# Two-layer hybrid trunk: feed-forward, pooled, recurrent and attention mixing, cross attention

A Trainium2 kernel in Tile, and a series of changes to it. Each change is traced through the code, then its result is given.

Each of the two layers runs `ffn`, `mixer`, `cross` and a second `ffn` over a transposed residual held as eight `[128, 512]` tiles in `self.x`. The weights stream as an ordered list of chunks: the SP queue loads `raw`, ScalarE and VectorE split it into float32r `hi` and `lo` tiles, and `mm3` adds three TensorE products of those parts in PSUM. Activations take 74 rotating slots of tag `s`, PSUM has eight one-bank slots, and constants and parameters stay in pool `cp`. Attention is cut into steps that `tick` issues inside and between projections; the self-attention scores add a forget-gate running sum, which a selector matmul takes from the rows of `ch`. Tile derives the waits from the tile accesses, and slot reuse in each tag is what bounds how far loads and splits run ahead.

## The inputs

The reference program's inputs, by name, type and shape:

~~~text
x: float32 [1, 512, 1024]
mem: float32 [1, 256, 1024]
g_ffn1: float32 [2, 1024]
w_ffn1_in: float32 [2, 1024, 5632]
w_ffn1_out: float32 [2, 2816, 1024]
g_mix: float32 [2, 1024]
w_in: float32 [2, 1024, 7176]
b_f: float32 [2, 8]
b_gate: float32 [2, 3072]
w_pool: float32 [2, 4, 128, 128]
pool_scale: float32 [2, 512]
w_up_a: float32 [2, 512, 1024]
conv_w: float32 [2, 4, 1024]
conv_b: float32 [2, 1024]
w_rg_a: float32 [2, 8, 128, 128]
b_rg_a: float32 [2, 1024]
w_rg_x: float32 [2, 8, 128, 128]
b_rg_x: float32 [2, 1024]
lru_lambda: float32 [2, 1024]
w_up_b: float32 [2, 1024, 1024]
w_up_c: float32 [2, 512, 1024]
w_o: float32 [2, 1024, 1024]
g_cross: float32 [2, 1024]
g_mem: float32 [2, 1024]
w_xq: float32 [2, 1024, 1024]
w_xkv: float32 [2, 1024, 2048]
w_xo: float32 [2, 1024, 1024]
g_ffn2: float32 [2, 1024]
w_ffn2_in: float32 [2, 1024, 5632]
w_ffn2_out: float32 [2, 2816, 1024]
g_final: float32 [1024]
~~~

## The kernel

This version passes the check below.

~~~python
import math
from contextlib import ExitStack
import numpy as np
import concourse.bass as bass
import concourse.tile as tile
from concourse import mybir
F32 = mybir.dt.float32
F32R = mybir.dt.float32r
AF = mybir.ActivationFunctionType
ALU = mybir.AluOpType
AX = mybir.AxisListType
P = 128
D = 1024
S = 512
L = 2
KD = D // P
DFF = 2816
KF = DFF // P
NM = 256
EPS = 1e-6
N_HEADS = 8
WINDOWS = (2, 4, 8, 16)
NEG = -1e30
C_XA, C_XB, C_GB, C_Q, C_K, C_V, C_FL, C_G = 0, 512, 1536, 2560, 3072, 3584, 4096, 4104
PCOLS = {}
_n = 0
for _name, _w in (
    ("g_ffn1", 8), ("g_mix", 8), ("g_cross", 8), ("g_mem", 8), ("g_ffn2", 8),
    ("pool_scale", 4), ("conv_w", 32), ("conv_b", 8), ("b_f", 1),
    ("b_gate", 24), ("b_rg_a", 8), ("b_rg_x", 8), ("lru_lambda", 8),
):
    PCOLS[_name] = _n
    _n += _w
NPL = _n
NPAR = L * NPL + KD
K_ID, K_MASK, K_ONES, K_FIX, K_SEL = 0, 128, 256, 384, 448
NCONST = 448 + 8 * P
FF_SPLIT = ((0, 8), (8, 16), (16, 22))
def chunk_order():
    out = []
    for l in range(L):
        def ffn(f):
            for j in range(KF):
                out.append((("a", l, f, j), f"w_ffn{f}_in", ((l * KF + j) * 2) * D, D))
                out.append((("b", l, f, j), f"w_ffn{f}_in", ((l * KF + j) * 2 + 1) * D, D))
            for m in range(KD):
                for c, (k0, k1) in enumerate(FF_SPLIT):
                    out.append((("o", l, f, m, c), f"w_ffn{f}_out",
                                ((l * KD + m) * KF + k0) * P, (k1 - k0) * P))
        def win(kind, i):
            base = {"xa": 0, "xb": 4, "gb": 12, "q": 20, "k": 24, "fl": 28, "gA": 29, "gB": 37, "gC": 45}
            out.append(((kind, l, i), "w_in", (l * 53 + base[kind] + i) * D, D))
        def up(kind, i, kt):
            out.append(((kind, l, i), kind, (l * KD + i) * kt * P, kt * P))
        ffn(1)
        for c in range(4):
            out.append((("v", l, c), "w_v", (l * 4 + c) * D, D))
        win("fl", 0)
        for p in range(4):
            win("k", p)
            win("q", p)
            win("xa", p)
        win("gA", 0)
        win("gA", 1)
        out.append((("wpool", l), "w_pool", l * 512, 512))
        up("w_up_a", 0, 4)
        up("w_up_a", 1, 4)
        for m in range(2, KD):
            win("gA", m)
            up("w_up_a", m, 4)
        for m in range(KD):
            win("xb", m)
            win("gb", m)
            win("gC", m)
            out.append((("rg", l, m), "w_rg", (l * KD + m) * 256, 256))
            up("w_up_c", m, 4)
        win("gB", 0)
        win("gB", 1)
        win("gB", 2)
        for m in range(KD):
            up("w_up_b", m, 8)
            if m + 3 < KD:
                win("gB", m + 3)
        for m in range(KD):
            up("w_o", m, 8)
        for m in range(KD):
            up("w_xk", m, 8)
        for c in range(8):
            out.append((("w_xv", l, c), "w_xv", (l * 8 + c) * D, D))
        for m in range(KD):
            up("w_xq", m, 8)
        for m in range(KD):
            up("w_xo", m, 8)
        ffn(2)
    return out
WEIGHTS = ("w_ffn1_in", "w_ffn1_out", "w_v", "w_in", "w_pool", "w_up_a", "w_rg", "w_up_c",
           "w_up_b", "w_o", "w_xk", "w_xv", "w_xq", "w_xo", "w_ffn2_in", "w_ffn2_out")
class Trunk:
    LEAD_DMA = 3
    LEAD_SPLIT = 2
    SLOTS = 74
    def __init__(self, ctx, tc, t):
        self.tc = tc
        self.nc = tc.nc
        self.t = t
        self.cp = ctx.enter_context(tc.tile_pool(name="cp", bufs=1))
        self.wp = ctx.enter_context(tc.tile_pool(name="wp", bufs=3))
        self.sp = ctx.enter_context(tc.tile_pool(name="sp", bufs=self.SLOTS))
        self.st = ctx.enter_context(tc.tile_pool(name="st", bufs=8))
        self.pp = ctx.enter_context(tc.tile_pool(name="pp", bufs=8, space=bass.MemoryType.PSUM))
        self.uid = 0
        self.chunks = chunk_order()
        self.n_dma = 0
        self.n_split = 0
        self.n_used = 0
        self.raw = {}
        self.split = {}
        self.steps = []
    def nm(self, s):
        self.uid += 1
        return f"{s}_{self.uid}"
    def slot(self, s="s", dt=F32):
        return self.sp.tile([P, S], dt, tag="s", name=self.nm(s))
    def slotr(self, s="r"):
        return self.slot(s, F32R)
    def psum(self, s="ps"):
        return self.pp.tile([P, S], F32, tag="ps", name=self.nm(s))
    def small(self, n=4):
        return self.st.tile([P, n], F32, tag="sm", name=self.nm("sm"))
    def fill(self, upto_dma, upto_split):
        nc = self.nc
        n = len(self.chunks)
        while self.n_dma < min(n, max(upto_dma, upto_split)):
            key, src, c0, w = self.chunks[self.n_dma]
            raw = self.wp.tile([P, w], F32, tag="raw", name=self.nm("raw"), bufs=4)
            nc.sync.dma_start(raw, self.t[src][:, c0:c0 + w])
            self.raw[self.n_dma] = raw
            self.n_dma += 1
        while self.n_split < min(n, upto_split):
            key, src, c0, w = self.chunks[self.n_split]
            raw = self.raw.pop(self.n_split)
            hi = self.wp.tile([P, w], F32R, tag="hi", name=self.nm("hi"), bufs=3)
            lo = self.wp.tile([P, w], F32R, tag="lo", name=self.nm("lo"), bufs=3)
            nc.scalar.activation(hi, raw, AF.Copy)
            nc.vector.tensor_sub(lo, raw, hi)
            self.split[self.n_split] = (hi, lo)
            self.n_split += 1
    def W(self, *key):
        i = self.n_used
        assert self.chunks[i][0] == key, (self.chunks[i][0], key)
        self.fill(i + 1 + self.LEAD_DMA, i + self.LEAD_SPLIT)
        self.fill(0, i + 1)
        self.n_used += 1
        return self.split.pop(i)
    def mm3(self, out, lh, ll, rh, rl, start, stop):
        mm = self.nc.tensor.matmul
        mm(out, lh, rh, start=start, stop=False)
        mm(out, lh, rl, start=False, stop=False)
        mm(out, ll, rh, start=False, stop=stop)
    def hilo(self, src, rows=None):
        hi, lo = self.slotr("h"), self.slotr("l")
        self.nc.scalar.activation(hi, src, AF.Copy)
        self.nc.vector.tensor_sub(lo, src, hi)
        return hi, lo
    def hilo_scaled(self, src, scale):
        hi, lo = self.slotr("h"), self.slotr("l")
        f = AF.Copy if isinstance(scale, float) else AF.Identity
        self.nc.scalar.activation(hi, src, f, scale=scale)
        self.nc.vector.scalar_tensor_tensor(lo, src, scale, hi, ALU.mult, ALU.subtract)
        return hi, lo
    def kt_mm(self, ps, w, rhs, k0, k1, kn, tick=True):
        wh, wl = w
        for k in range(k0, k1):
            self.mm3(ps, wh[:, k * P:(k + 1) * P], wl[:, k * P:(k + 1) * P], rhs[k][0], rhs[k][1],
                     k == 0, k == kn - 1)
            if tick and k == kn // 2 - 1 and kn == 8:
                self.tick()
    def proj(self, key, rhs, kn=KD):
        w = self.W(*key)
        ps = self.psum()
        self.kt_mm(ps, w, rhs, 0, kn, kn)
        self.tick()
        return ps
    def proj_group(self, keys, rhs, kn=KD, late=1):
        ws = [self.W(*k) for k in keys]
        pss = [self.psum() for _ in keys]
        for ps, w in zip(pss, ws):
            self.kt_mm(ps, w, rhs, 0, kn - late, kn, tick=False)
        for ps, w in zip(pss, ws):
            self.kt_mm(ps, w, rhs, kn - late, kn, kn, tick=False)
        return pss
    def tick(self):
        if self.steps:
            self.steps.pop(0)()
    def drain_steps(self):
        while self.steps:
            self.tick()
    def norm_part(self, k, gcol):
        nc = self.nc
        x = self.x[k]
        self.u[k] = self.hilo_scaled(x, self.par[:, gcol + k:gcol + k + 1])
        self.square_part(k)
    def square_part(self, k):
        nc = self.nc
        x = self.x[k]
        if k == 0:
            self.acc = self.slot("acc")
            nc.scalar.activation(self.acc, x, AF.Square)
        else:
            sq = self.slot("sq")
            nc.scalar.activation(sq, x, AF.Square)
            nc.gpsimd.tensor_add(self.acc, self.acc, sq)
    def rstd(self, acc, n, out=None):
        nc = self.nc
        ps = self.psum("stat")
        nc.tensor.matmul(ps[:, :n], self.ones, acc[:, :n], start=True, stop=True)
        r = out if out is not None else self.slot("r")
        sd = self.slot("sd")
        nc.scalar.activation(sd[:, :n], ps[:, :n], AF.Sqrt, bias=self.eps, scale=1.0 / D)
        nc.vector.reciprocal(r[:, :n], sd[:, :n])
        return r
    def setup(self):
        nc = self.nc
        cp = self.cp
        t = self.t
        self.par = cp.tile([P, NPAR], F32, tag="par", name="par")
        nc.scalar.dma_start(self.par, t["par"])
        self.x = []
        for k in range(KD):
            xk = self.slot("x")
            (nc.scalar if k % 2 else nc.sync).dma_start(xk, t["x"][k * P:(k + 1) * P, :])
            self.x.append(xk)
        self.u = [None] * KD
        cst = cp.tile([P, K_SEL], F32, tag="cst", name="cst")
        nc.scalar.dma_start(cst, t["const"][:, :K_SEL])
        self.ident = cst[:, K_ID:K_ID + P]
        self.ones = cst[:, K_ONES:K_ONES + P]
        self.fix = cst[:, K_FIX:K_FIX + 64]
        self.eps = cp.tile([P, 1], F32, tag="eps", name="eps")
        nc.vector.memset(self.eps, EPS)
        for k in range(KD):
            self.norm_part(k, PCOLS["g_ffn1"])
        self.idr = cp.tile([P, P], F32R, tag="idr", name="idr")
        self.maskr = cp.tile([P, P], F32R, tag="maskr", name="maskr")
        self.selr = cp.tile([P, 8 * P], F32R, tag="selr", name="selr")
        nc.scalar.activation(self.idr, self.ident, AF.Copy)
        nc.scalar.activation(self.maskr, cst[:, K_MASK:K_MASK + P], AF.Copy)
        for i in range(2):
            sl = self.slot("sel")
            nc.scalar.dma_start(sl, t["const"][:, K_SEL + i * 512:K_SEL + (i + 1) * 512])
            nc.scalar.activation(self.selr[:, i * 512:(i + 1) * 512], sl, AF.Copy)
        self.xp = []
        for i in range(2):
            xp = cp.tile([P, 16 + S], F32, tag=f"xp{i}", name=f"xp{i}")
            nc.gpsimd.memset(xp[:, :16], 0.0)
            self.xp.append(xp)
        self.xt = []
        for i in range(2):
            xt = cp.tile([P, 16 + S], F32, tag=f"xt{i}", name=f"xt{i}")
            self.xt.append(xt)
        self.n_xp = 0
        self.params()
        self.mem_rstd()
    def pcol(self, name, l, i=0, n=1):
        c = l * NPL + PCOLS[name] + i
        return self.par[:, c:c + n]
    def params(self):
        nc = self.nc
        V = nc.vector
        cp = self.cp
        self.hb = cp.tile([P, L, 40], F32, tag="hb", name="hb")
        lam = cp.tile([P, L * 8], F32, tag="lam", name="lam")
        for l in range(L):
            V.tensor_scalar(self.hb[:, l, :], self.pcol("b_gate", l, 0, 40), 0.5, None, ALU.mult)
            V.tensor_copy(lam[:, l * 8:(l + 1) * 8], self.pcol("lru_lambda", l, 0, 8))
        n = L * 8
        y = cp.tile([P, n], F32, tag="spy", name="spy")
        s = cp.tile([P, n], F32, tag="sps", name="sps")
        s2 = cp.tile([P, n], F32, tag="sps2", name="sps2")
        h = cp.tile([P, n], F32, tag="sph", name="sph")
        nc.scalar.activation(y, lam, AF.Abs)
        nc.scalar.activation(y, y, AF.Exp, scale=-1.0)
        V.tensor_scalar(s, y, 2.0, None, ALU.add)
        V.reciprocal(s, s)
        V.tensor_mul(s, s, y)
        V.tensor_mul(s2, s, s)
        V.tensor_scalar(h, s2, 1.0 / 17.0, None, ALU.mult)
        for d in (15.0, 13.0, 11.0, 9.0, 7.0, 5.0, 3.0):
            V.scalar_tensor_tensor(h, h, 1.0 / d, s2, ALU.add, ALU.mult)
        V.scalar_tensor_tensor(h, h, 1.0, s, ALU.add, ALU.mult)
        V.tensor_scalar(lam, lam, -1.0, 0.0, ALU.mult, ALU.max)
        V.scalar_tensor_tensor(h, h, 2.0, lam, ALU.mult, ALU.add)
        self.p4 = cp.tile([P, n], F32, tag="p4", name="p4")
        self.n4 = cp.tile([P, n], F32, tag="n4", name="n4")
        V.tensor_scalar(self.p4, h, 4.0, None, ALU.mult)
        V.tensor_scalar(self.n4, h, -4.0, None, ALU.mult)
    def mem_load(self):
        out = []
        for c in range(4):
            m = self.slot("mem")
            for j in range(2):
                k = 2 * c + j
                self.nc.sync.dma_start(m[:, j * NM:(j + 1) * NM], self.t["mem"][k * P:(k + 1) * P, :])
            out.append(m)
        return out
    def mem_rstd(self):
        nc = self.nc
        mem = self.mem_load()
        acc = None
        for c in range(4):
            sq = self.slot("sq")
            nc.scalar.activation(sq, mem[c], AF.Square)
            if acc is None:
                acc = sq
            else:
                nc.gpsimd.tensor_add(acc, acc, sq)
        nc.gpsimd.tensor_add(acc[:, :NM], acc[:, :NM], acc[:, NM:])
        self.mem_acc = acc
    def ffn(self, l, f, g_next):
        nc = self.nc
        V = nc.vector
        u = self.u
        pss = self.proj_group([("a", l, f, 0), ("b", l, f, 0)], u)
        r = self.rstd(self.acc, S)
        if l == 0 and f == 1:
            self.r_mem = self.cp.tile([P, NM], F32, tag="rmem", name="rmem")
            self.rstd(self.mem_acc, NM, out=self.r_mem)
        g = []
        for j in range(KF):
            if j:
                psa = self.proj(("a", l, f, j), u)
            else:
                psa = pss[0]
            a = self.slot("fa")
            V.tensor_mul(a, psa, r)
            nc.scalar.activation(a, a, AF.Silu)
            if j:
                psb = self.proj(("b", l, f, j), u)
            else:
                psb = pss[1]
            b = self.slot("fb")
            V.tensor_mul(b, psb, r)
            V.tensor_mul(b, b, a)
            g.append(self.hilo(b))
        for m in range(KD):
            ps = self.psum()
            for c, (k0, k1) in enumerate(FF_SPLIT):
                wh, wl = self.W("o", l, f, m, c)
                for k in range(k0, k1):
                    o = (k - k0) * P
                    self.mm3(ps, wh[:, o:o + P], wl[:, o:o + P], g[k][0], g[k][1], k == 0, k == KF - 1)
            V.scalar_tensor_tensor(self.x[m], ps, 0.5, self.x[m], ALU.mult, ALU.add)
            g_next(m)
    def next_xp(self):
        self.n_xp += 1
        return self.xp[self.n_xp % 2]
    def mixer(self, l):
        nc = self.nc
        V = nc.vector
        A = nc.scalar
        mm = nc.tensor.matmul
        u = self.u
        psv = [self.psum("v") for _ in range(4)]
        for c in range(4):
            wh, wl = self.W("v", l, c)
            for kk in range(2):
                k = 2 * c + kk
                mh, ml = wh[:, kk * S:(kk + 1) * S], wl[:, kk * S:(kk + 1) * S]
                for b in range(4):
                    uh, ul = u[k][0][:, b * P:(b + 1) * P], u[k][1][:, b * P:(b + 1) * P]
                    mm(psv[b], uh, mh, start=(k == 0), stop=False)
                    mm(psv[b], uh, ml, start=False, stop=False)
                    mm(psv[b], ul, mh, start=False, stop=(k == KD - 1))
        r = self.rstd(self.acc, S)
        ps = self.proj(("fl", l, 0), u)
        z, e, ch = self.slot("z"), self.slot("e"), self.slotr("ch")
        V.tensor_mul(z, ps, r)
        V.tensor_scalar(z, z, self.pcol("b_f", l), None, ALU.add)
        A.activation(e, z, AF.Abs)
        A.activation(e, e, AF.Exp, scale=-1.0)
        A.activation(e, e, AF.Ln, bias=1.0)
        V.tensor_scalar(z, z, 0.0, None, ALU.min)
        V.tensor_sub(z, e, z)
        V.memset(e, 1.0)
        V.tensor_tensor_scan(z, e, z, 0.0, ALU.mult, ALU.add)
        V.tensor_copy(ch, z)
        V.tensor_sub(ch[32:64], z[32:64], ch[32:64])
        V.tensor_sub(ch[96:], z[96:], ch[96:])
        heads = {}
        Oh = []
        vparts = []
        def k_evac(ps):
            kf = self.slot("kf")
            V.tensor_mul(kf, ps, r)
            return self.hilo(kf)
        def q_evac(ps):
            qf = self.slot("qf")
            V.scalar_tensor_tensor(qf, ps, 0.125, r, ALU.mult, ALU.mult)
            return self.hilo(qf)
        def v_evac():
            pt = self.psum("rt")
            for b in range(4):
                nc.tensor.transpose(pt[:, b * P:(b + 1) * P], r[:, b * P:(b + 1) * P], self.ident)
            rt = self.small()
            V.tensor_copy(rt, pt.rearrange("p (b c) -> p b c", b=4)[:, :, 0])
            for b in range(4):
                vparts.append(self.hilo_scaled(psv[b], rt[:, b:b + 1]))
        probs = {}
        ptr = {}
        pso = {}
        def score(h, i):
            (qh, ql), (kh, kl) = heads[h // 2]
            e = (h % 2) * 64
            w = (i + 1) * P
            ps = self.psum("sc")
            qs = slice(i * P, (i + 1) * P)
            mm(ps[:, :w], self.selr[e:e + 64, h * P:(h + 1) * P], ch[e:e + 64, :w], start=True, stop=False)
            mm(ps[:, i * P:w], self.idr, self.maskr, start=False, stop=False)
            mm(ps[:, :w], qh[e:e + 64, qs], kh[e:e + 64, :w], start=False, stop=False)
            mm(ps[:, :w], qh[e:e + 64, qs], kl[e:e + 64, :w], start=False, stop=False)
            mm(ps[:, :w], ql[e:e + 64, qs], kh[e:e + 64, :w], start=False, stop=True)
            sm = self.small()
            V.tensor_reduce(sm[:, 0:1], ps[:, :w], AX.X, ALU.max, negate=True)
            p = self.slot("p")
            A.activation(p[:, :w], ps[:, :w], AF.Exp, bias=sm[:, 0:1], accum_out=sm[:, 1:2])
            V.reciprocal(sm[:, 2:3], sm[:, 1:2])
            V.tensor_scalar(p[:, :w], p[:, :w], sm[:, 2:3], None, ALU.mult)
            probs[h, i] = p
        def transp(h, j):
            ps = self.psum("pt")
            for i in range(j, 4):
                o = (i - j) * P
                nc.tensor.transpose(ps[:, o:o + P], probs[h, i][:, j * P:(j + 1) * P], self.ident)
            w = (4 - j) * P
            hi, lo = self.slotr("pth"), self.slotr("ptl")
            A.activation(hi[:, :w], ps[:, :w], AF.Copy)
            V.tensor_sub(lo[:, :w], ps[:, :w], hi[:, :w])
            ptr[h, j] = (hi, lo)
        def pv(h, j):
            p = h // 2
            if j == 0:
                pso[h] = self.psum("o")
            w = (4 - j) * P
            ps = pso[h]
            vh, vl = vparts[j]
            hi, lo = ptr.pop((h, j))
            self.mm3(ps[:, j * P:], vh[:, p * P:(p + 1) * P], vl[:, p * P:(p + 1) * P],
                     hi[:, :w], lo[:, :w], j == 0, j == 3)
            if j == 3:
                if h % 2 == 0:
                    Oh.append((self.slotr("oh"), self.slotr("ol")))
                oh, ol = Oh[p]
                rs = slice((h % 2) * 64, (h % 2) * 64 + 64)
                A.activation(oh[rs], ps[rs], AF.Copy)
                V.tensor_sub(ol[rs], ps[rs], oh[rs])
        def step(n):
            def go():
                if n < 32:
                    score(n // 4, n % 4)
                if 4 <= n < 36:
                    transp((n - 4) // 4, (n - 4) % 4)
                if 5 <= n < 37:
                    pv((n - 5) // 4, (n - 5) % 4)
            return go
        pooled = []
        def pool(ps, g):
            w = WINDOWS[g]
            xp = self.next_xp()
            V.tensor_mul(xp[:, 16:], ps, r)
            src = xp
            d = 1
            i = 0
            while d < w:
                dst = self.xt[i % 2]
                lo = 2 * d - 1
                nc.gpsimd.tensor_add(dst[:, lo:], src[:, lo:], src[:, lo - d:16 + S - d])
                src = dst
                d *= 2
                i += 1
            V.tensor_mul(src[:, 16:32], src[:, 16:32], self.fix[:, g * 16:(g + 1) * 16])
            df = self.slot("d")
            V.scalar_tensor_tensor(df, src[:, 16:], 1.0 / w, xp[:, 16:], ALU.mult, ALU.subtract)
            pooled.append(self.hilo(df))
        def gate(ps, i):
            tg = self.slot("tg")
            V.tensor_mul(tg, ps, r)
            A.activation(tg, tg, AF.Tanh, scale=0.5, bias=self.hb[:, l, i:i + 1])
            return tg
        todo = [step(n) for n in range(37)]
        for p in range(4):
            kk = k_evac(self.proj(("k", l, p), u))
            if p == 0:
                v_evac()
            qq = q_evac(self.proj(("q", l, p), u))
            heads[p] = (qq, kk)
            self.steps += todo[8 * p:8 * p + 8]
            if p == 3:
                self.steps += todo[32:]
            pool(self.proj(("xa", l, p), u), p)
        merged = [None] * KD
        def y_a(m, tg):
            ps = self.proj(("w_up_a", l, m), Aparts, 4)
            merged[m] = tg
            V.scalar_tensor_tensor(tg, tg, 1.0, ps, ALU.add, ALU.mult)
        ga = [gate(self.proj(("gA", l, m), u), m) for m in range(2)]
        wh, wl = self.W("wpool", l)
        Aparts = []
        for g in range(4):
            ps = self.psum()
            self.mm3(ps, wh[:, g * P:(g + 1) * P], wl[:, g * P:(g + 1) * P], pooled[g][0], pooled[g][1],
                     True, True)
            Aparts.append(self.hilo_scaled(ps, self.pcol("pool_scale", l, g)))
        self.tick()
        y_a(0, ga[0])
        y_a(1, ga[1])
        for m in range(2, KD):
            tg = gate(self.proj(("gA", l, m), u), m)
            y_a(m, tg)
        def conv(ps, m):
            xp = self.next_xp()
            V.tensor_mul(xp[:, 16:], ps, r)
            xc = self.slot("xc")
            A.activation(xc, xp[:, 16:], AF.Identity, scale=self.pcol("conv_w", l, 24 + m),
                         bias=self.pcol("conv_b", l, m))
            for k in range(3):
                V.scalar_tensor_tensor(xc, xp[:, 13 + k:13 + k + S], self.pcol("conv_w", l, k * 8 + m), xc,
                                       ALU.mult, ALU.add)
            return xc, self.hilo(xc)
        c1 = 0.044715
        c0 = math.sqrt(2.0 / math.pi)
        def gelu2(ps):
            g1, s2 = self.slot("g1"), self.slot("g2")
            V.tensor_mul(g1, ps, r)
            A.activation(s2, g1, AF.Square)
            V.scalar_tensor_tensor(s2, s2, 1.0 / c1, g1, ALU.add, ALU.mult)
            A.activation(s2, s2, AF.Tanh, scale=c0 * c1)
            V.scalar_tensor_tensor(g1, s2, 1.0, g1, ALU.add, ALU.mult)
            return g1
        def lru(m, xc, xparts, ge):
            wh, wl = self.W("rg", l, m)
            psa, psx = self.psum(), self.psum()
            self.mm3(psa, wh[:, :P], wl[:, :P], xparts[0], xparts[1], True, True)
            self.mm3(psx, wh[:, P:], wl[:, P:], xparts[0], xparts[1], True, True)
            tr, ti, a = self.slot("tr"), self.slot("ti"), self.slot("a")
            A.activation(tr, psa, AF.Tanh, scale=0.5, bias=self.hb[:, l, 24 + m:25 + m])
            A.activation(ti, psx, AF.Tanh, scale=0.5, bias=self.hb[:, l, 32 + m:33 + m])
            p4, n4 = self.p4[:, l * 8 + m:l * 8 + m + 1], self.n4[:, l * 8 + m:l * 8 + m + 1]
            A.activation(a, tr, AF.Exp, scale=n4, bias=n4)
            A.activation(tr, tr, AF.Tanh, scale=p4, bias=p4)
            a2 = self.slot("a2")
            A.activation(a2, a, AF.Square)
            V.scalar_tensor_tensor(a2, a2, 1.0, tr, ALU.add, ALU.mult)
            A.activation(a2, a2, AF.Sqrt, scale=0.25)
            V.scalar_tensor_tensor(ti, ti, 1.0, xc, ALU.add, ALU.mult)
            V.tensor_mul(ti, ti, a2)
            V.tensor_tensor_scan(a2, a, ti, 0.0, ALU.mult, ALU.add)
            V.tensor_mul(a2, a2, ge)
            return self.hilo_scaled(a2, 0.5)
        Bp = []
        for m in range(KD):
            xc, xparts = conv(self.proj(("xb", l, m), u), m)
            ge = gelu2(self.proj(("gb", l, m), u))
            tg = gate(self.proj(("gC", l, m), u), 16 + m)
            Bp.append(lru(m, xc, xparts, ge))
            if m == 0:
                self.drain_steps()
            ps = self.proj(("w_up_c", l, m), Oh, 4)
            V.scalar_tensor_tensor(tg, tg, 1.0, ps, ALU.add, ALU.mult)
            nc.gpsimd.tensor_add(merged[m], merged[m], tg)
        gb = [gate(self.proj(("gB", l, m), u), 8 + m) for m in range(3)]
        mp = []
        for m in range(KD):
            ps = self.proj(("w_up_b", l, m), Bp)
            tg = gb.pop(0)
            V.scalar_tensor_tensor(tg, tg, 1.0, ps, ALU.add, ALU.mult)
            V.tensor_add(tg, tg, merged[m])
            mp.append(self.hilo_scaled(tg, 0.5))
            if m + 3 < KD:
                gb.append(gate(self.proj(("gB", l, m + 3), u), 8 + m + 3))
        def x_add(m, ps):
            V.tensor_add(self.x[m], ps, self.x[m])
            self.norm_part(m, l * NPL + PCOLS["g_cross"])
        self.mem_parts(l)
        pss = self.proj_group([("w_o", l, 0), ("w_o", l, 1)], mp)
        x_add(0, pss[0])
        x_add(1, pss[1])
        for m in range(2, KD):
            x_add(m, self.proj(("w_o", l, m), mp))
    def mem_parts(self, l):
        nc = self.nc
        mem = self.mem_load()
        self.mg = []
        for c in range(4):
            hi, lo = self.slotr("mgh"), self.slotr("mgl")
            for j in range(2):
                cs = slice(j * NM, (j + 1) * NM)
                g = self.pcol("g_mem", l, 2 * c + j)
                nc.vector.tensor_mul(mem[c][:, cs], mem[c][:, cs], self.r_mem)
                nc.scalar.activation(hi[:, cs], mem[c][:, cs], AF.Identity, scale=g)
                nc.vector.scalar_tensor_tensor(lo[:, cs], mem[c][:, cs], g, hi[:, cs], ALU.mult, ALU.subtract)
                self.mg.append((hi[:, cs], lo[:, cs]))
    def cross(self, l):
        nc = self.nc
        V = nc.vector
        A = nc.scalar
        mm = nc.tensor.matmul
        u = self.u
        mg = self.mg
        K = []
        for h in range(4):
            ps = self.psum("xk")
            for c in range(2):
                w = self.W("w_xk", l, 2 * h + c)
                self.kt_mm(ps[:, c * NM:(c + 1) * NM], w, mg, 0, KD, KD)
            K.append(self.hilo(ps))
        Vp = {}
        for hh in range(2):
            pss = [self.psum("xv") for _ in range(2)]
            for c in range(4):
                wh, wl = self.W("w_xv", l, hh * 4 + c)
                for kk in range(2):
                    k = 2 * c + kk
                    mh, ml = wh[:, kk * S:(kk + 1) * S], wl[:, kk * S:(kk + 1) * S]
                    for b in range(2):
                        gh, gl = mg[k][0][:, b * P:(b + 1) * P], mg[k][1][:, b * P:(b + 1) * P]
                        mm(pss[b], gh, mh, start=(k == 0), stop=False)
                        mm(pss[b], gh, ml, start=False, stop=False)
                        mm(pss[b], gl, mh, start=False, stop=(k == KD - 1))
            for b in range(2):
                Vp[hh, b] = self.hilo(pss[b])
        r = self.rstd(self.acc, S)
        Q = []
        O = []
        probs = {}
        ptr = {}
        pso = {}
        def score(h, e):
            ps = self.psum("sc")
            kh, kl = K[h]
            for ii in range(2):
                qs = slice((2 * e + ii) * P, (2 * e + ii + 1) * P)
                os_ = slice(ii * NM, (ii + 1) * NM)
                for c in range(2):
                    qh, ql = Q[2 * h + c]
                    cs = slice(c * NM, (c + 1) * NM)
                    self.mm3(ps[:, os_], qh[:, qs], ql[:, qs], kh[:, cs], kl[:, cs], c == 0, c == 1)
            sm = self.small(8)
            V.tensor_reduce(sm[:, 0:2], ps.rearrange("p (a b) -> p a b", a=2), AX.X, ALU.max, negate=True)
            p = self.slot("p")
            for ii in range(2):
                os_ = slice(ii * NM, (ii + 1) * NM)
                A.activation(p[:, os_], ps[:, os_], AF.Exp, bias=sm[:, ii:ii + 1], accum_out=sm[:, 2 + ii:3 + ii])
            V.reciprocal(sm[:, 4:6], sm[:, 2:4])
            for ii in range(2):
                os_ = slice(ii * NM, (ii + 1) * NM)
                V.tensor_scalar(p[:, os_], p[:, os_], sm[:, 4 + ii:5 + ii], None, ALU.mult)
            probs[h, e] = p
        def transp(h, j):
            ps = self.psum("pt")
            for i in range(4):
                o = (i % 2) * NM + j * P
                nc.tensor.transpose(ps[:, i * P:(i + 1) * P], probs[h, i // 2][:, o:o + P], self.ident)
            ptr[h, j] = self.hilo(ps)
        def pv(h):
            for c in range(2):
                ps = self.psum("o")
                for j in range(2):
                    vh, vl = Vp[h // 2, j]
                    o = (h % 2) * NM + c * P
                    hi, lo = ptr[h, j]
                    self.mm3(ps, vh[:, o:o + P], vl[:, o:o + P], hi, lo, j == 0, j == 1)
                O.append(self.hilo(ps))
        def q_chunk(c):
            ps = self.proj(("w_xq", l, c), u)
            qf = self.slot("qf")
            V.scalar_tensor_tensor(qf, ps, 1.0 / 16.0, r, ALU.mult, ALU.mult)
            Q.append(self.hilo(qf))
        def steps_of(h):
            return [lambda: score(h, 0), lambda: score(h, 1),
                    lambda: (transp(h, 0), transp(h, 1)), lambda: pv(h)]
        q_chunk(0)
        q_chunk(1)
        for h in range(3):
            q_chunk(2 * h + 2)
            self.steps += steps_of(h)
            q_chunk(2 * h + 3)
        keys = [("w_xo", l, 0), ("w_xo", l, 1)]
        ws = [self.W(*k) for k in keys]
        pss = [self.psum() for _ in keys]
        def part(k0, k1):
            for ps, w in zip(pss, ws):
                self.kt_mm(ps, w, O, k0, k1, KD, tick=False)
        score(3, 0)
        self.tick()
        score(3, 1)
        self.tick()
        self.drain_steps()
        part(0, 2)
        transp(3, 0)
        transp(3, 1)
        part(2, 4)
        pv(3)
        part(4, 6)
        part(6, 8)
        def x_add(m, ps):
            V.tensor_add(self.x[m], ps, self.x[m])
            self.norm_part(m, l * NPL + PCOLS["g_ffn2"])
        x_add(0, pss[0])
        x_add(1, pss[1])
        for m in range(2, KD):
            x_add(m, self.proj(("w_xo", l, m), O))
    def run(self, out):
        nc = self.nc
        self.setup()
        for l in range(L):
            self.ffn(l, 1, lambda m: self.norm_part(m, l * NPL + PCOLS["g_mix"]))
            self.mixer(l)
            self.cross(l)
            if l + 1 < L:
                self.ffn(l, 2, lambda m: self.norm_part(m, (l + 1) * NPL + PCOLS["g_ffn1"]))
            else:
                xg = []
                def last(m):
                    self.square_part(m)
                    s = self.slot("xg")
                    c = L * NPL + m
                    nc.scalar.activation(s, self.x[m], AF.Identity, scale=self.par[:, c:c + 1])
                    xg.append(s)
                self.ffn(l, 2, last)
                r = self.rstd(self.acc, S)
                for m in range(KD):
                    e = nc.gpsimd if m % 3 == 2 else nc.vector
                    e.tensor_mul(xg[m], xg[m], r)
                    (nc.scalar if m % 2 else nc.sync).dma_start(out[m * P:(m + 1) * P, :], xg[m])
def hybrid_trunk_kernel(tc, t, out):
    nc = tc.nc
    with ExitStack() as ctx:
        ctx.enter_context(nc.allow_low_precision("operands split into float32r parts"))
        tr = Trunk(ctx, tc, t)
        ctx.enter_context(tc.manual_schedule())
        tr.run(out)
def _cols(w, n0, n):
    k = w.shape[0] // P
    return w[:, n0:n0 + n].reshape(k, P, n).transpose(1, 0, 2)
def _pack(blocks):
    return np.ascontiguousarray(np.concatenate([b.reshape(P, -1) for b in blocks], axis=1))
def lay_out(i):
    i = {k: np.asarray(v) for k, v in i.items()}
    t = {}
    for f in (1, 2):
        wi, wo = i[f"w_ffn{f}_in"], i[f"w_ffn{f}_out"]
        t[f"w_ffn{f}_in"] = _pack([_cols(wi[l], o + j * P, P) for l in range(L) for j in range(KF)
                                   for o in (0, DFF)])
        t[f"w_ffn{f}_out"] = _pack([_cols(wo[l], m * P, P) for l in range(L) for m in range(KD)])
    win = i["w_in"]
    def kblk(w, n0, c):
        return _cols(w[2 * c * P:2 * (c + 1) * P], n0, S)
    t["w_v"] = _pack([kblk(win[l], C_V, c) for l in range(L) for c in range(4)])
    blocks = []
    for l in range(L):
        w = win[l]
        for base, n in ((C_XA, 4), (C_XB, 8), (C_GB, 8), (C_Q, 4), (C_K, 4)):
            blocks += [_cols(w, base + m * P, P) for m in range(n)]
        fl = np.zeros((D, P), w.dtype)
        for o in range(0, P, 32):
            fl[:, o:o + 8] = w[:, C_FL:C_FL + 8]
        blocks.append(_cols(fl, 0, P))
        blocks += [_cols(w, C_G + m * P, P) for m in range(24)]
    t["w_in"] = _pack(blocks)
    t["w_pool"] = _pack([i["w_pool"][l].transpose(1, 0, 2) for l in range(L)])
    t["w_rg"] = _pack([x for l in range(L) for m in range(KD)
                       for x in (i["w_rg_a"][l, m], i["w_rg_x"][l, m])])
    for name in ("w_up_a", "w_up_b", "w_up_c", "w_o", "w_xq", "w_xo"):
        t[name] = _pack([_cols(i[name][l], m * P, P) for l in range(L) for m in range(KD)])
    kv = i["w_xkv"]
    t["w_xk"] = _pack([_cols(kv[l], m * P, P) for l in range(L) for m in range(KD)])
    t["w_xv"] = _pack([kblk(kv[l], D + hh * S, c) for l in range(L) for hh in range(2) for c in range(4)])
    par = np.zeros((P, NPAR), np.float32)
    for l in range(L):
        for name, c in PCOLS.items():
            c += l * NPL
            if name == "b_f":
                for o in range(0, P, 32):
                    par[o:o + 8, c] = i["b_f"][l]
                continue
            v = i[name][l].reshape(-1, P).T
            par[:, c:c + v.shape[1]] = v
    par[:, L * NPL:] = i["g_final"].reshape(-1, P).T
    t["par"] = par
    const = np.zeros((P, NCONST), np.float32)
    const[:, K_ID:K_ID + P] = np.eye(P)
    const[:, K_MASK:K_MASK + P] = np.triu(np.full((P, P), NEG, np.float32), 1)
    const[:, K_ONES:K_ONES + P] = 1.0
    for g, w in enumerate(WINDOWS):
        const[:, K_FIX + g * 16:K_FIX + (g + 1) * 16] = w / np.minimum(np.arange(1, 17), w)
    for h in range(N_HEADS):
        const[h::32, K_SEL + h * P:K_SEL + (h + 1) * P] = 1.0
    t["const"] = const
    t["x"] = np.ascontiguousarray(i["x"][0].T)
    t["mem"] = np.ascontiguousarray(i["mem"][0].T)
    return t
def kernel(**inputs):
    import concourse.bacc as _bacc
    from concourse.bass_utils import run_bass_kernel_spmd as _run
    t = lay_out(inputs)
    nc = _bacc.Bacc("TRN2", target_bir_lowering=False, num_devices=1)
    arrays, args = {}, {}
    for name, a in t.items():
        arrays[f"in_{name}_dram"] = a
        args[name] = nc.dram_tensor(f"in_{name}_dram", a.shape, mybir.dt.from_np(a.dtype),
                                    kind="ExternalInput").ap()
    out = nc.dram_tensor("out_0_dram", (D, S), mybir.dt.from_np(np.dtype("float32")),
                         kind="ExternalOutput").ap()
    with tile.TileContext(nc) as tc:
        hybrid_trunk_kernel(tc, args, out)
    r = _run(nc, [arrays], core_ids=[0])
    return np.ascontiguousarray(np.asarray(r.results[0]["out_0_dram"]).T)[None]
~~~

## The check

Each version is built for the chip and then run in the instruction-level simulator with its race detector on. The run must end, and the outputs must be finite and agree with the reference within bounds. A version can fail by a data race (a PSUM bank conflict among them), a semaphore race, a deadlock, NaN or inf, wrong values, a read of memory that it has not written, or a refusal by the build. The simulator fills memory that was never written with NaN and refuses most reads of bytes that still belong to an earlier tile. Tile gives a tile its slot at its first write; tiles of one tag take their slots in the order in which the code first writes them, while other ready work may be reordered; a deadlock over slots is found when the kernel is built.

## Change 1, to the kernel above

~~~diff
--- before.py
+++ after.py
@@ -96,8 +96,8 @@
 WEIGHTS = ("w_ffn1_in", "w_ffn1_out", "w_v", "w_in", "w_pool", "w_up_a", "w_rg", "w_up_c",
            "w_up_b", "w_o", "w_xk", "w_xv", "w_xq", "w_xo", "w_ffn2_in", "w_ffn2_out")
 class Trunk:
-    LEAD_DMA = 3
-    LEAD_SPLIT = 2
+    RAWS = 4
+    SPLITS = 3
     SLOTS = 74
     def __init__(self, ctx, tc, t):
         self.tc = tc
@@ -113,6 +113,7 @@
         self.n_dma = 0
         self.n_split = 0
         self.n_used = 0
+        self.n_free = 0
         self.raw = {}
         self.split = {}
         self.steps = []
@@ -127,29 +128,33 @@
         return self.pp.tile([P, S], F32, tag="ps", name=self.nm(s))
     def small(self, n=4):
         return self.st.tile([P, n], F32, tag="sm", name=self.nm("sm"))
-    def fill(self, upto_dma, upto_split):
+    def fill(self):
         nc = self.nc
         n = len(self.chunks)
-        while self.n_dma < min(n, max(upto_dma, upto_split)):
-            key, src, c0, w = self.chunks[self.n_dma]
-            raw = self.wp.tile([P, w], F32, tag="raw", name=self.nm("raw"), bufs=4)
-            nc.sync.dma_start(raw, self.t[src][:, c0:c0 + w])
+        while self.n_split < min(n, self.n_free + self.SPLITS):
+            i = self.n_split
+            self.load(i + 1)
+            w = self.chunks[i][3]
+            raw = self.raw.pop(i)
+            hi = self.wp.tile([P, w], F32R, tag="hi", name=self.nm("hi"), bufs=self.SPLITS)
+            lo = self.wp.tile([P, w], F32R, tag="lo", name=self.nm("lo"), bufs=self.SPLITS)
+            nc.scalar.activation(hi, raw, AF.Copy)
+            nc.vector.tensor_sub(lo, raw, hi)
+            self.split[i] = (hi, lo)
+            self.n_split += 1
+        self.load(self.n_split + self.RAWS)
+    def load(self, upto):
+        while self.n_dma < min(len(self.chunks), upto):
+            _, src, c0, w = self.chunks[self.n_dma]
+            raw = self.wp.tile([P, w], F32, tag="raw", name=self.nm("raw"), bufs=self.RAWS)
+            self.nc.sync.dma_start(raw, self.t[src][:, c0:c0 + w])
             self.raw[self.n_dma] = raw
             self.n_dma += 1
-        while self.n_split < min(n, upto_split):
-            key, src, c0, w = self.chunks[self.n_split]
-            raw = self.raw.pop(self.n_split)
-            hi = self.wp.tile([P, w], F32R, tag="hi", name=self.nm("hi"), bufs=3)
-            lo = self.wp.tile([P, w], F32R, tag="lo", name=self.nm("lo"), bufs=3)
-            nc.scalar.activation(hi, raw, AF.Copy)
-            nc.vector.tensor_sub(lo, raw, hi)
-            self.split[self.n_split] = (hi, lo)
-            self.n_split += 1
-    def W(self, *key):
+    def W(self, *key, hold=0):
         i = self.n_used
         assert self.chunks[i][0] == key, (self.chunks[i][0], key)
-        self.fill(i + 1 + self.LEAD_DMA, i + self.LEAD_SPLIT)
-        self.fill(0, i + 1)
+        self.n_free = i - hold
+        self.fill()
         self.n_used += 1
         return self.split.pop(i)
     def mm3(self, out, lh, ll, rh, rl, start, stop):
@@ -182,7 +187,7 @@
         self.tick()
         return ps
     def proj_group(self, keys, rhs, kn=KD, late=1):
-        ws = [self.W(*k) for k in keys]
+        ws = [self.W(*k, hold=i) for i, k in enumerate(keys)]
         pss = [self.psum() for _ in keys]
         for ps, w in zip(pss, ws):
             self.kt_mm(ps, w, rhs, 0, kn - late, kn, tick=False)
@@ -685,7 +690,7 @@
             self.steps += steps_of(h)
             q_chunk(2 * h + 3)
         keys = [("w_xo", l, 0), ("w_xo", l, 1)]
-        ws = [self.W(*k) for k in keys]
+        ws = [self.W(*k, hold=i) for i, k in enumerate(keys)]
         pss = [self.psum() for _ in keys]
         def part(k0, k1):
             for ps, w in zip(pss, ws):
~~~

The change replaces the fixed lead counts of `fill` with filling governed by `n_free`, `SPLITS` and `RAWS`, and adds a `hold` argument to `W`. Two things are to be checked: whether every chunk's `hi` and `lo` tiles have had all their matmuls issued before a later split needs their slots, and whether `load` never has more than `RAWS` unsplit `raw` tiles outstanding.

`W` sets `self.n_free = i - hold`, and `fill` splits while `self.n_split < min(n, self.n_free + self.SPLITS)`. With `hold` 0 the newest split is chunk i + 2. Tags `hi` and `lo` have three slots, so it takes those of chunk i − 1. `proj`, the `"o"` loop and the `"v"`, `"wpool"`, `"rg"`, `"w_xk"` and `"w_xv"` sites issue a chunk's matmuls right after its `W`, ahead of the next one. The two pair sites call `W` twice first, but the second call has `hold` 1, so its limit stays at i + 3 for first key i and it splits nothing new. Every split waits only for matmuls already issued.

The last line of `fill`, `self.load(self.n_split + self.RAWS)`, ends at chunk `n_split` + 3. The first call splits 0 to 2 and then loads 3 to 6: four unsplit tiles in four slots. Raw `n_split` + 3 takes the slot of raw `n_split` − 1, whose `activation` and `tensor_sub` are already issued.

Both kinds of wait point back to earlier instructions, so no circle over slots forms.

Verdict: it passes the check.

Result: the version passed the check.

## Change 2, on top of change 1

~~~diff
--- before.py
+++ after.py
@@ -187,7 +187,7 @@
         self.tick()
         return ps
     def proj_group(self, keys, rhs, kn=KD, late=1):
-        ws = [self.W(*k, hold=i) for i, k in enumerate(keys)]
+        ws = [self.W(*k) for k in keys]
         pss = [self.psum() for _ in keys]
         for ps, w in zip(pss, ws):
             self.kt_mm(ps, w, rhs, 0, kn - late, kn, tick=False)
~~~

The change drops the `hold=i` argument from the `W` calls in `proj_group`, so each call there uses the default of zero. Two things are to be checked: whether the splits issued by the second `W` call need no slot of the first key's `hi` and `lo`, and whether the matmuls in `proj_group` can release those tiles without waiting on work queued behind these splits.

Let the first key be chunk i. Its `W` call sets `n_free` to i and splits through i + 2; the second call sets `n_free` to i + 1 and also splits i + 3. The three slots of `hi` and of `lo` hold i, i + 1 and i + 2, so the split of i + 3 needs the slots of chunk i, whose matmuls come later in the code. ScalarE and VectorE therefore wait there for TensorE.

Those matmuls read the tiles of i and i + 1, both split ahead of i + 3. Their `rhs` is `u`, written by earlier `norm_part` calls, or `mp`, written by `hilo_scaled` before the group. The PSUM tiles used before have had their readers issued. TensorE thus runs k = 0 to 6 for both keys and then k = 7 for chunk i, which frees its `hi` and `lo`.

Raw i + 7, queued next, waits for the split of i + 3 and holds up later work on the SP queue, none of which the group reads; raws i and i + 1 are ahead of it. The `Sqrt` of `rstd` sits behind the split, but the group does not read it. The waits form a chain that ends.

Verdict: it passes the check.

Result: the version passed the check.

## Change 3, to the kernel above

~~~diff
--- before.py
+++ after.py
@@ -794,7 +794,8 @@
     for g, w in enumerate(WINDOWS):
         const[:, K_FIX + g * 16:K_FIX + (g + 1) * 16] = w / np.minimum(np.arange(1, 17), w)
     for h in range(N_HEADS):
-        const[h::32, K_SEL + h * P:K_SEL + (h + 1) * P] = 1.0
+        const[h, K_SEL + h * P:K_SEL + (h + 1) * P] = 1.0
+        const[32 + h, K_SEL + h * P:K_SEL + (h + 1) * P] = 1.0
     t["const"] = const
     t["x"] = np.ascontiguousarray(i["x"][0].T)
     t["mem"] = np.ascontiguousarray(i["mem"][0].T)
~~~

The change has `lay_out` write the selector ones of each head at rows `h` and `32 + h` of `const`, in place of every row of `h::32`. Two things are to be checked: whether the even heads' slice `selr[0:64]` selects both the high and the residual rows of `ch`, and whether the odd heads' slice `selr[64:128]` in `score` does the same.

`ch` holds the running sum as two parts: rows 0 to 31 and 64 to 95 keep the rounded copy of `z`, while `V.tensor_sub(ch[32:64], z[32:64], ch[32:64])` and its twin for `ch[96:]` put the residual in the other two groups. For an even head `e` is 0, so `score` contracts `selr[0:64]` with `ch[0:64]`. Ones at rows `h` and `32 + h` pick the high and the residual part, and these heads are right.

For an odd head `e = (h % 2) * 64` is 64, so the first matmul uses `selr[64:128]`. `const` starts as `np.zeros`, and rows `64 + h` and `96 + h` of the head's block now stay 0. That matmul, with `start=True`, writes zeros, and the later matmuls add only the mask and the query-key products.

The missing term is a cumulative sum that differs from key to key, so the softmax does not cancel it. Heads 1, 3, 5 and 7 weight their keys without the forget gate, and rows 64 to 127 of every `Oh` pair carry finite but wrong values into `w_up_c` and the output.

Verdict: it gives wrong values.

Result: the version gave wrong values.

~~~text
output 0 (1, 512, 1024): relative error 5.350e-01 (under 2e-2 is asked for); farthest at (0, 499, 481): -8.604944229125977 for 1.7127201557159424
~~~

## Change 4, to the kernel above

~~~diff
--- before.py
+++ after.py
@@ -98,7 +98,7 @@
 class Trunk:
     LEAD_DMA = 3
     LEAD_SPLIT = 2
-    SLOTS = 74
+    SLOTS = 75
     def __init__(self, ctx, tc, t):
         self.tc = tc
         self.nc = tc.nc
~~~

The change raises `SLOTS`, the buffer count of pool `sp`, from 74 to 75. Two things are to be checked: whether 75 slots of `[P, S]` fit in the usable SBUF bytes of a partition beside `cp`, `wp` and `st`, and whether every tile of tag `s` still finds a released slot at its first write in code order.

Per partition, `cp` holds `par` 1096 bytes, `cst` 1792, `selr` 4096, `idr` and `maskr` 1024, the four `xp` and `xt` tiles 8448, `rmem` 1024, and `eps`, `hb`, `lam`, the four `sp*` tiles, `p4` and `n4` 772: 18,252 in all. `wp` has 4 + 3 + 3 slots of 4096 bytes, 40,960. `st` has 8 slots sized for `small(8)`, 256. The three pools take 59,468 bytes before any padding.

The Trainium skill's page "SBUF — State Buffer" gives 224 KiB per partition less 16 KiB of descriptor scratch, about 208 KiB or 212,992 bytes. That leaves about 153,500 for `sp`. Its slot is 512 fp32 values, 2048 bytes, and 75 of them ask for 153,600, which is 150 KiB and a little more than is left.

For slot order, tag `s` keeps its sequence of first writes, and one more slot only lets a first write come sooner; no wait is added. The space decides: pool `sp` cannot be placed beside the others, and the build refuses the kernel.

Verdict: the build refuses it.

Result: the version was refused by the build.

~~~text
ValueError: Not enough space for pool "sp" with 150 kb per partition, max_allocated=0 in MemoryType.SB. There was 149.96875 kb per partition left
  Pool allocated at kernel.py:108
  line 815, in kernel: hybrid_trunk_kernel(tc, args, out)
  line 737, in hybrid_trunk_kernel: with ExitStack() as ctx:
~~~

## Change 5, to the kernel above

~~~diff
--- before.py
+++ after.py
@@ -762,8 +762,8 @@
         for base, n in ((C_XA, 4), (C_XB, 8), (C_GB, 8), (C_Q, 4), (C_K, 4)):
             blocks += [_cols(w, base + m * P, P) for m in range(n)]
         fl = np.zeros((D, P), w.dtype)
-        for o in range(0, P, 32):
-            fl[:, o:o + 8] = w[:, C_FL:C_FL + 8]
+        fl[:, 0:8] = w[:, C_FL:C_FL + 8]
+        fl[:, 32:40] = w[:, C_FL:C_FL + 8]
         blocks.append(_cols(fl, 0, P))
         blocks += [_cols(w, C_G + m * P, P) for m in range(24)]
     t["w_in"] = _pack(blocks)
~~~

The change has `lay_out` copy the `C_FL` columns of `w_in` into columns 0 to 7 and 32 to 39 of `fl`, in place of all four 32-column groups. Two things are to be checked: whether rows 64 to 127 of `ch` carry the forget sums that `score` reads for odd heads, and whether rows 0 to 63 carry the high and residual parts for even heads.

The `fl` block is the stationary operand of `self.proj(("fl", l, 0), u)`. By the Trainium skill's page "TensorE: Matmul & The Clock Gate" a matmul gives `lhsT.T @ rhs`, so column c of `fl` becomes partition c of `ps`. Columns 64 to 127 are now zero, so those partitions of `ps` are 0 and `V.tensor_mul(z, ps, r)` leaves 0. `lay_out` still writes `b_f` at rows 0, 32, 64 and 96 onward, so after the add row `64 + h` of `z` is `b_f[h]` at all 512 positions. The scan turns that into a straight ramp that does not depend on the input. For odd heads `score` reads `ch[64:128]`, where rows `64 + h` and `96 + h` are the high and residual parts of this ramp.

For even heads columns 0 to 7 and 32 to 39 are filled, so rows `h` and `32 + h` of `ch` carry the true sum's high and residual parts.

Heads 1, 3, 5 and 7 thus add a key bias that lacks the projected forget logits. It differs from the true one from key to key, which the softmax does not cancel, and finite wrong values reach `Oh` and the output.

Verdict: it gives wrong values.

Result: the version gave wrong values.

~~~text
output 0 (1, 512, 1024): relative error 4.282e-01 (under 2e-2 is asked for); farthest at (0, 480, 381): 5.0602898597717285 for -3.698647975921631
~~~
